# A change to a kernel

A Trainium2 kernel in Tile. Each change is traced through the code before it is run; then its result is given, and at the end why.

## The inputs

From the reference program:

~~~python
D_MODEL = 1024
BATCH = 1
SEQ = 512
DEPTH = 1
CTX_LEN = 256
GRID_W = 64
CHUNK = 64
N_DIR = 2
GLA_HEADS = 4
GLA_DK = 64
GLA_DV = 128
GLA_RANK = 16
GLA_TAU = 16.0
GLA_QK = GLA_HEADS * GLA_DK
GLA_V = GLA_HEADS * GLA_DV
GDN_HEADS = 4
GDN_DK = 128
GDN_DV = 128
GDN_QK = GDN_HEADS * GDN_DK
GDN_V = GDN_HEADS * GDN_DV
CONV_K = 3
CONV_CH = 2 * GDN_QK + GDN_V
EPS = 1e-6
SPLIT_SIZES = (GLA_QK, GLA_QK, GLA_V, GLA_V, N_DIR * GLA_RANK,
               GDN_QK, GDN_QK, GDN_V, GDN_V, N_DIR * GDN_HEADS, N_DIR * GDN_HEADS,
               2 * D_MODEL)
D_IN = sum(SPLIT_SIZES)
DEPTH_2 = 2
HEAD_DIM = 64
NSA_HEADS = 4
NSA_KV_HEADS = 1
CMP_LEN = 32
CMP_STRIDE = 16
CMP_HIDDEN = 128
SEL_BLOCK = 64
SEL_TOP = 16
NSA_WINDOW = 512
MLA_HEADS = 4
MLA_Q_RANK = 256
MLA_KV_RANK = 128
MLA_NOPE = 64
MLA_ROPE = 32
MLA_V = 64
ROPE_THETA = 10000.0
SWA_HEADS = 8
SWA_KV_HEADS = 1
SWA_WINDOW = 128
REL_BUCKETS = 32
REL_MAX_DIST = 512
N_BIAS_HEADS = NSA_HEADS + SWA_HEADS
NEG = -1e30
def setup_inputs(seed=0):
    out = dict(first_inputs(seed))
    for name, value in second_inputs(seed + 1).items():
        if name != "x":
            out[name + "_2"] = value
    return out
def setup_inputs(seed=0):
    import zlib
    import numpy as np
    out = dict(_drawn_inputs(seed))
    spreads = {}
    factors = {'c_ctx': 2.693,
     'gla_ub': 5.999,
     'gla_onorm': 4.464,
     'gdn_onorm': 4.427,
     'b_gate': 4.251,
     'mla_q_norm_2': 3.016,
     'swa_sinks_2': 6.147}
    for name, (base, spread) in spreads.items():
        noise = np.random.default_rng([zlib.crc32(name.encode()), seed]).standard_normal(out[name].shape)
        drawn = base * np.exp(spread * noise) if base else spread * noise
        out[name] = __import__('jax').numpy.asarray(drawn.astype(out[name].dtype))
    for name, factor in factors.items():
        out[name] = (out[name] * factor).astype(out[name].dtype)
    return out
~~~

## The kernel

This version passes the check below. Parts that the changes do not touch are left out, as marked.

~~~python
import math
from contextlib import ExitStack
from itertools import zip_longest
import numpy as np
import concourse.bass as bass
import concourse.tile as tile
from concourse import mybir
F32 = mybir.dt.float32
F32R = mybir.dt.float32r
I32 = mybir.dt.int32
AF = mybir.ActivationFunctionType
ALU = mybir.AluOpType
AX = mybir.AxisListType
PSUM = bass.MemoryType.PSUM
DRAM = bass.MemoryType.DRAM
P = 128
D = 1024
KT = D // P
T = 512
TC = 256
TA = T + TC
NT = T // P
NTC = TC // P
EPS = 1e-6
NEG = -1e30
X0 = TC
def const_tables():
    c = {}
    s, t = np.arange(P)[:, None], np.arange(64)[None, :]
    m = s % 64
    c["mx_f"] = np.where(t < m, 0.0, -NEG)
    c["mx_b"] = np.where(t > m, 0.0, -NEG)
    c["mn_f"] = np.where(m <= t, 0.0, NEG)
    c["mn_b"] = np.where(m >= t, 0.0, NEG)
    t = np.arange(P)[None, :]
    c["blk2"] = m // 32 == np.arange(2)[None]
    return {k: np.ascontiguousarray(v, np.float32) for k, v in c.items()}
def const_tables_gla():
    c = {}
    s, t = np.arange(P)[:, None], np.arange(P)[None, :]
    c["diag2"] = 2.0 * np.eye(P)
    for m in (64, 32, 16, 8, 4, 2, 1):
        c[f"gl{m}"] = (s // (2 * m) == t // (2 * m)) & (s // m != t // m)
    return {k: np.ascontiguousarray(v, np.float32) for k, v in c.items()}
def const_tables_tri():
    c = {}
    s, t = np.arange(P)[:, None], np.arange(P)[None, :]
    same = s // 64 == t // 64
    c["tri_f"] = same & (s <= t)
    c["tri_b"] = same & (s >= t)
    c["tri_a"] = same
    return {k: np.ascontiguousarray(v, np.float32) for k, v in c.items()}
def t5_bucket(d):
    d = np.maximum(d, 0)
    large = 16 + (np.log(np.maximum(d, 1).astype(np.float32) / np.float32(16))
                  / np.float32(math.log(512 / 16)) * np.float32(16)).astype(np.int32)
    return np.where(d < 16, d, np.minimum(large, 31))
# ... lines 58 to 79 left out
    return {k: np.ascontiguousarray(v, np.float32) for k, v in c.items()}, hot
def packed(tables):
    at, n = {}, 0
    for name, v in tables.items():
        at[name] = (n, v.shape[1])
        n += v.shape[1]
    return at, n
TABLES = (const_tables(), *const_tables_2(), const_tables_gla(), const_tables_tri())
BANKS = {
    "sb": "CC", "mm": "A", "sm": "EBBE", "cm0": "ACCC", "cm1": "CCC", "tr": "D", "f": "B", "b": "C", "o": "DD",
    "g": "EE", "st": "EBCCDE", "s": "B", "ot": "C", "oo": "DE", "nv": "AA", "nk": "DC", "nc": "BDACEE",
    "nq": "B", "ng": "AAACE", "lq": "A", "lk": "A", "gb": "AABBCCDE", "sq": "A", "mp": "BA", "gp": "A",
    "lx": "AE", "ly": "B", "gt": "BD", "fa": "A", "fb": "A", "fc": "A", "mt": "BBDD", "ga": "A", "sn": "BBE",
    "on": "C", "no": "D", "sc": "ED", "oc": "EAE", "sl": "B", "ol": "C", "lo": "AD", "ro": "ABBADEBB"
}
class K:
    def __init__(self, tc, ins, ctx):
        self.tc, self.nc, self.ins, self.ctx = tc, tc.nc, ins, ctx
        self.n = 0
        self.flip = 0
        self.split_on = "PVV"
        self.step = 256
        self.tables = {}
        self.turn = {}
    def pool(self, name, bufs=1, space=None, stack=None, side=None):
        kw = {} if space is None else {"space": space}
        if side:
            kw["side"] = side
        return (stack or self.ctx).enter_context(self.tc.tile_pool(name=name, bufs=bufs, **kw))
    def t(self, pool, shape, dt=F32, tag=None, bufs=None):
        self.n += 1
        kw = {} if bufs is None else {"bufs": bufs}
        return pool.tile(list(shape), dt, tag=tag or f"t{self.n}", name=f"{tag or 't'}_{self.n}", **kw)
    def one(self, stack, shape, dt=F32, side=None):
        self.n += 1
        return self.t(self.pool(f"p{self.n}", stack=stack, side=side), shape, dt)
    def ps(self, name="sm"):
        self.turn[name] = self.turn.get(name, -1) + 1
        tags = BANKS[name]
        tag = tags[self.turn[name] % len(tags)]
        return self.t(self.psum, [P, 512], F32, tag=tag, bufs=1 + (tag in "ABC"))
    def load_tables(self, which, stack=None, side=None, rows=P, t=None):
        at, n = packed(TABLES[which])
        if t is None:
            t = self.t(self.pool(f"tables{which}", stack=stack, side=side), [P, n], F32)
        self.nc.sync.dma_start(t[:rows], self.ins[f"const{which}"][:rows])
        self.tables.update({name: t[:, a:a + m] for name, (a, m) in at.items()})
    def const(self, name):
        return self.tables[name]
def mm(k, out, lhsT, rhs, start=True, stop=True, **kw):
    return k.nc.tensor.matmul(out, lhsT, rhs, start=start, stop=stop, **kw)
def tr(k, out, in_):
    return k.nc.tensor.transpose(out, in_, k.ident[:in_.shape[0], :in_.shape[0]])
def flat(ap):
    names = " ".join(f"d{i}" for i in range(len(ap.shape)))
    return ap.rearrange(f"{names} -> ({names})") if len(ap.shape) > 1 else ap
def bc(ap, shape):
    return ap.to_broadcast(shape)
def split(k, raw, hi, lo):
    k.nc.scalar.copy(hi, raw)
    k.flip += 1
    eng = k.nc.gpsimd if k.split_on[k.flip % len(k.split_on)] == "P" else k.nc.vector
    eng.tensor_tensor(lo, raw, hi.bitcast(F32), op=ALU.subtract)
class Weights:
    def __init__(self, k, src, pieces, kt=KT, width=P, home=None):
        w = src.rearrange("(kt p) n -> p kt n", p=P)
        self.per = max(1, 512 // width)
        self.tiles = []
        gaps, at0 = [], 0
        for at, n in sorted((at, n) for _, n, at in pieces) + [(width, 0)]:
            if at > at0:
                gaps.append((at0, at))
            at0 = at + n
        for k0 in range(0, kt, self.per):
            n = min(self.per, kt - k0)
            raw = k.t(k.wpool, [P, n, width], F32, tag="wraw", bufs=k.w_bufs)
            hi, lo = home[k0 // self.per] if home else [k.t(k.wpool, [P, n, width], F32R, tag=tag, bufs=k.w_bufs)
                                                        for tag in ("whi", "wlo")]
            for g0, g1 in gaps:
                k.nc.gpsimd.memset(raw[:, :, g0:g1], 0.0)
            for col, m, at in pieces:
                k.nc.sync.dma_start(raw[:, :, at:at + m], w[:, k0:k0 + n, col:col + m])
            split(k, raw, hi, lo)
            self.tiles.append((hi, lo))
    def __call__(self, kt, c0, n):
        return [x[:, kt % self.per, c0:c0 + n] for x in self.tiles[kt // self.per]]
def three(k, out, a, b, first, last):
    (ahi, alo), (bhi, blo) = a, b
    mm(k, out, ahi, bhi, start=first, stop=False)
    mm(k, out, ahi, blo, start=False, stop=False)
    mm(k, out, alo, bhi, start=False, stop=last)
def project(k, w, h, n=T, c0=0, tag="mm", step=None):
    ps = k.ps(tag)
    h = [x if isinstance(x, list) else [x[:, kt] for kt in range(x.shape[1])] for x in h]
    m = len(h[0])
    step = step or k.step
    for a in range(0, n, step):
        b = min(a + step, n)
        for kt in range(m):
            three(k, ps[:, a:b], w(kt, c0, P), [x[kt][:, a:b] for x in h], kt == 0, kt == m - 1)
    return ps[:, :n]
def by_tokens(k, w, h, tt, n, ps):
    for kt in range(KT):
        three(k, ps[:, :n], [x[:, kt, tt * P:tt * P + P] for x in h], w(kt, 0, n), kt == 0, kt == KT - 1)
    return ps[:, :n]
def power(k, out, x, scale, eps):
    nc = k.nc
    nc.vector.tensor_scalar(out, x, scale, eps, op0=ALU.mult, op1=ALU.add)
    nc.gpsimd.tensor_tensor(out, out, k.mhalf[:out.shape[0], :out.shape[1]], op=ALU.pow)
def rms_rows(k, pool, x, n, tag):
    nc = k.nc
    junk = k.t(pool, [P, n], F32, tag="junk", bufs=2)
    ss = k.t(pool, [P, 1], F32, tag=tag + "ss", bufs=4)
    nc.scalar.activation(junk, x, AF.Square, accum_out=ss)
    r = k.t(pool, [P, 1], F32, tag=tag + "r", bufs=4)
    power(k, r, ss, 1.0 / n, EPS)
    return r
def setup(k):
    nc = k.nc
    k.cpool = k.pool("consts")
    k.dram = k.pool("dram", space=DRAM)
    k.psum = k.pool("psum", space=PSUM)
    k.wpool = k.pool("w")
    k.w_bufs = 4
    k.ident = k.t(k.cpool, [P, P], F32)
    k.mhalf = k.t(k.cpool, [P, 32], F32)
    nc.vector.memset(k.mhalf, -0.5)
    k.ones = k.t(k.cpool, [P, P], F32)
    nc.vector.memset(k.ones, 1.0)
def load_vectors(k, stack):
    nc, ins, pool = k.nc, k.ins, k.cpool
    first = [("c", "c", 8), ("c_ctx", "c_ctx", 8)]
    rows = [("b_mod", "b_mod", 24), ("norm_g", "norm_g", 8),
            ("b_gate", "b_gate", 16), ("gla_ub", "gla_ub", 4),
            ("q_norm", "mla_q_norm_2", 4), ("kv_norm", "mla_kv_norm_2", 2),
            ("gla_onorm", "gla_onorm", 1), ("gdn_onorm", "gdn_onorm", 1)]
    k.vec = {}
    tmp = k.pool("vec", stack=stack, side="right")
    def columns(names, queue):
        total = sum(n for _, _, n in names)
        st = k.t(tmp, [P, P])
        out = k.t(pool, [P, total])
        a = 0
        for name, src, n in names:
            queue.dma_start(st[a:a + n], flat(ins[src]).rearrange("(b p) -> b p", p=P))
            k.vec[name] = out[:, a:a + n]
            a += n
        ps = k.ps("st")
        tr(k, ps[:, :total], st[:total])
        nc.vector.tensor_copy(out, ps[:, :total])
        return out
    nc.scalar.dma_start(k.ident, ins["ident"])
    k.vec["cc"] = columns(first, nc.scalar)
    yield
    k.conv = columns([("conv", "gdn_conv", 108)], nc.gpsimd).rearrange("p (a b) -> p a b", b=12)
    columns(rows, nc.gpsimd)
    k.bgate2 = k.t(pool, [P, 16])
    nc.vector.tensor_scalar(k.bgate2, k.vec["b_gate"], 0.5, None, op0=ALU.mult)
    yield
def modulate(k, hx, hc, lhs, tab, tri, room):
    nc, ins = k.nc, k.ins
    V, A, G = nc.vector, nc.scalar, nc.gpsimd
    room = [r.rearrange("p a b c -> p (a b c)")[:, i:i + D] for r in room for i in range(0, r[0].size(), D)]
    with ExitStack() as es:
        vectors = load_vectors(k, es)
        next(vectors)
        pre = k.pool("pre", stack=es, side="right")
        xres = k.t(pre, [P, NT, D], F32)
        cres = k.t(pre, [P, NTC, D], F32)
        for dst, src, n in ((cres, ins["ctx"][0], NTC), (xres, ins["x"][0], NT)):
            for a in range(0, n, 2):
                nc.scalar.dma_start(dst[:, a:a + 2], src[a * P:(a + 2) * P].rearrange("(t p) d -> p t d", p=P))
        xT = k.t(pre, [P, KT, T], F32)
        cT = k.t(pre, [P, KT, TC], F32)
        sc = k.t(pre, [P, 16], F32)
        A.activation(sc, k.vec["cc"], AF.Tanh, scale=0.5)
        V.scalar_tensor_tensor(sc, sc, 1.0, k.vec["cc"], op0=ALU.add, op1=ALU.mult)
        wide = k.t(pre, [P, KT, 32], F32)
        G.memset(wide, 0.0)
        V.tensor_scalar(wide[:, :, 0:2], sc.rearrange("p (v kt) -> p kt v", v=2), 0.5, None, op0=ALU.mult)
        G.tensor_copy(lhs, wide[:, :, 0:2])
        next(vectors)
        mod = [(k.ps("mm")) for _ in range(2)]
        for j in range(2):
            for kt in range(0, KT, 2):
                for u in range(2):
                    w = room[(8 * j + kt + u) % len(room)].rearrange("p (a n) -> p a n", a=2)
                    c = u * D + 512 * j
                    nc.sync.dma_start(w, ins["w_mod"][0, kt * P:(kt + 2) * P, c:c + 512].rearrange("(a p) n -> p a n", p=P))
                    for a in range(2):
                        mm(k, mod[j][32 * u:32 * u + 32], wide[:, kt + a], w[:, a], kt + a == 0, kt + a == KT - 1)
        k.load_tables(4, t=tri)
        k.load_tables(0, t=tab)
        for src, n, dst in ((cres, NTC, cT), (xres, NT, xT)):
            for tt in range(n):
                r = rms_rows(k, pre, src[:, tt], D, "x")
                V.tensor_scalar(src[:, tt], src[:, tt], r, None, op0=ALU.mult)
            for kt in range(KT):
                ps = k.ps("st")
                for tt in range(n):
                    tr(k, ps[:, tt * P:(tt + 1) * P], src[:, tt, kt * P:(kt + 1) * P])
                (V.tensor_copy if kt % 2 else A.copy)(dst[:, kt], ps[:, :n * P])
        for j in range(2):
            modsb = k.t(pre, [64, 512], F32)
            V.tensor_copy(modsb, mod[j][:64])
            ps = k.ps("st")
            for b in range(4):
                tr(k, ps[:, b * 64:(b + 1) * 64], modsb[:, b * P:(b + 1) * P])
            half = ps[:, :256].rearrange("p (b u r) -> p u b r", b=4, u=2)
            bmod = k.vec["b_mod"][:, :16].rearrange("p (u b) -> p u b", u=2)[:, :, 4 * j:4 * j + 4]
            cols = k.t(pre, [P, 2, 2, 4], F32)
            for v in range(2):
                V.tensor_tensor(cols[:, v], half[:, :, :, v], bmod, op=ALU.add)
                V.scalar_tensor_tensor(cols[:, v, 1], cols[:, v, 1], 1.0, k.vec["norm_g"][:, 4 * j:4 * j + 4],
                                       op0=ALU.add, op1=ALU.mult)
            for v, src, (hi, lo) in ((1, cT, hc), (0, xT, hx)):
                for b in range(4):
                    kt = 4 * j + b
                    shift, scale = (cols[:, v, u, b:b + 1] for u in range(2))
                    A.activation(hi[:, kt], src[:, kt], AF.Identity, scale=scale, bias=shift)
                    V.tensor_scalar(src[:, kt], src[:, kt], scale, shift, op0=ALU.mult, op1=ALU.add)
                    (G if v or b == 3 else V).tensor_tensor(lo[:, kt], src[:, kt], hi[:, kt].bitcast(F32), op=ALU.subtract)
def silu2(k, out, x, tmp=None):
    tmp = out if tmp is None else tmp
    k.nc.scalar.activation(tmp, x, AF.Tanh, scale=0.5)
    k.nc.vector.scalar_tensor_tensor(out, tmp, 1.0, x, op0=ALU.add, op1=ALU.mult)
def first_block(k, es):
    spill = {n: k.t(k.dram, [m, P, T], F32) for n, m in (("ma", 8), ("bg", 4), ("mb", 8))}
    spill["gt"] = k.t(k.dram, [2, 512], F32)
    win = k.ins["w_in"][0]
    em = ExitStack()
    with ExitStack() as e0:
        rq = k.t(k.cpool, [P, NT, 4], F32)
        op = k.pool("o", stack=e0, side="right")
        with ExitStack() as e1:
            hx = [k.one(e1, [P, KT, T], F32R) for _ in range(2)]
            big = k.pool("fb", stack=e1)
            tab = k.t(big, [P, packed(TABLES[0])[1]])
            s = {"kn": k.t(big, [P, 6, 4, P], F32), "v": k.t(big, [P, 6, 4, P], F32),
                 "kc": k.t(big, [P, 4, TC], F32), "kq": k.t(big, [P, 4, 8, P], F32), "rq": rq}
            oa = k.t(op, [P, NT, 4, P], F32, tag="o", bufs=1)
            with ExitStack() as e2:
                hc = [k.one(e2, [P, KT, TC], F32R) for _ in range(2)]
                tri = k.one(e2, [P, 3 * P])
                lhs = k.t(big, [P, KT, 2], F32)
                modulate(k, hx, hc, lhs, tab, tri, [s[n] for n in ("kn", "v", "kq")])
                with ExitStack() as e3:
                    bias_rows(k, e3)
                cp = k.pool("conv", stack=e2)
                with ExitStack() as e3:
                    k.load_tables(3, e3, side="right")
                    lp = k.pool("gla", stack=e3, side="right")
                    gates = small_block(k, big, lp, win, hx, hc)
                    gla(k, lp, win, hx, hc, gates, oa, 0)
                    convs(k, cp, win, hx, hc, 0, s)
                    gla(k, lp, win, hx, hc, gates, oa, 1)
                convs(k, cp, win, hx, hc, 1, s)
            gp = k.pool("gdnp", stack=e0, side="right")
            gc = k.pool("gdnc", stack=e1, side="right")
            fp = k.pool("fill", stack=e1)
            ya = [k.one(e1, [P, 4, T], F32R) for _ in range(2)]
            k.split_on = "VP"
            gla_out(k, fp, win, hx, oa, ya)
            ob = k.t(op, [P, NT, 4, P], F32, tag="o", bufs=1)
            Ls = [k.t(gp, [P, 4, 6, 64], F32, tag="L", bufs=2) for _ in range(2)]
            AT = [gdn_scores(k, gp, gates, pp, s, Ls) for pp in range(2)]
            TT = [gdn_inverses(k, gp, gc, gates, d, Ls[d]) for d in range(2)]
            gdn_chains(k, gp, gc, gates, s, TT, AT, ob)
            gdn_gates(k, fp, win, hx, spill)
            yb = gdn_gated(k, gp, gc, ob, rq, spill)
            fillers(k, fp, win, hx, lhs, ya, spill)
        k.h = [k.one(es, [P, KT, T], F32R) for _ in range(2)]
        x = k.t(k.pool("x", stack=es), [P, NT, D], F32)
        k.lpool = k.pool("layer", stack=es)
        k.nc.sync.dma_start(x, k.ins["x"][0].rearrange("(t p) d -> p t d", p=P))
        k.split_on = "V"
        finish = merge(k, em, yb, spill, x)
    finish()
    k.split_on = "PV"
    em.close()
    return x
def residual_gate(k, pool, lhs, spill):
    nc = k.nc
    ps = k.ps("mm")
    for kt in range(KT):
        for j in range(2):
            w = k.t(k.wpool, [P, 512], F32, tag="wraw", bufs=k.w_bufs)
            nc.sync.dma_start(w, k.ins["w_mod"][0, kt * P:(kt + 1) * P, 2 * D + 512 * j:2 * D + 512 * j + 512])
            mm(k, ps[32 * j:32 * j + 2], lhs[:, kt], w, kt == 0, kt == KT - 1)
    y, bias = (k.t(pool, [P, T], F32, tag="fill", bufs=2) for _ in range(2))
    for j in range(2):
        nc.sync.dma_start(bias[32 * j:32 * j + 1], k.ins["b_mod"][0:1, 2 * D + 512 * j:2 * D + 512 * j + 512])
        nc.vector.tensor_tensor(y[32 * j:32 * j + 1], ps[32 * j:32 * j + 1], bias[32 * j:32 * j + 1], op=ALU.add)
        nc.sync.dma_start(spill["gt"][j:j + 1], y[32 * j:32 * j + 1])
def gdn_gates(k, pool, win, hx, spill):
    nc = k.nc
    for b in range(4):
        y = k.t(pool, [P, T], F32, tag="fill", bufs=2)
        silu2(k, y, project(k, Weights(k, win, [(3104 + P * b, P, 0)]), hx, T, tag="fa"))
        nc.sync.dma_start(spill["bg"][b], y)
def fillers(k, pool, win, hx, lhs, ya, spill):
    nc = k.nc
    for b in range(16):
        if b == 12:
            residual_gate(k, pool, lhs, spill)
        y = k.t(pool, [P, T], F32, tag="fill", bufs=2)
        ps = project(k, Weights(k, win, [(3632 + P * b, P, 0)]), hx, T, tag="fb")
        nc.scalar.activation(y, ps, AF.Tanh, bias=k.bgate2[:, b:b + 1], scale=0.5)
        if b < 8:
            if b % 2 == 0:
                w = Weights(k, k.ins["w_gla_out"][0], [(P * b, 256, 0)], kt=4, width=256)
            ps = project(k, w, ya, T, b % 2 * P, tag="fc")
            nc.vector.scalar_tensor_tensor(y, y, 1.0, ps, op0=ALU.add, op1=ALU.mult)
            nc.sync.dma_start(spill["ma"][b], y)
        else:
            nc.sync.dma_start(spill["mb"][b - 8], y)
def rows_out(k, mT, src, home, done, after=None):
    w = Weights(k, src, [(0, 512, 0)], width=512)
    ps = [k.ps("ro") for _ in range(NT)]
    for tt in range(NT):
        by_tokens(k, w, mT, tt, 512, ps[tt])
    w = Weights(k, src, [(512, 512, 0)], width=512, home=[[x[:, None] for x in h] for h in home])
    for tt in range(NT):
        done(tt, 0, ps[tt])
    for tt in range(NT + 1):
        if tt < NT:
            ps = k.ps("ro")
            by_tokens(k, w, mT, tt, 512, ps)
        if tt and after:
            after(tt - 1)
        if tt < NT:
            done(tt, 512, ps)
def gdn_gated(k, pool, small, ob, rq, spill):
    nc = k.nc
    V, A, G = nc.vector, nc.scalar, nc.gpsimd
    out = {}
    for half in (1, 0):
        hi = k.t(pool, [P, 1536], F32R, tag="L", bufs=2)[:, :D].rearrange("p (h n) -> p h n", h=4)
        lo = k.t(pool, [P, 4, 256], F32R, tag=("lt", "X")[half], bufs=1)
        ys = k.t(pool, [P, 6, 256], F32, tag=("TT", "row")[half], bufs=2 - half)[:, :4]
        nc.sync.dma_start(ys, spill["bg"][:, :, 256 * half:256 * half + 256].rearrange("h p n -> p h n"))
        for i in (2, 3) if half else (1, 0):
            ss, r2 = (k.t(small, [P, 4], F32, tag=tag, bufs=2) for tag in ("oss", "or2"))
            V.tensor_tensor(r2, rq[:, i], rq[:, i], op=ALU.mult)
            for h in range(4):
                junk = k.t(small, [P, 256], F32, tag="Y", bufs=2)[:, :P]
                A.activation(junk, ob[:, i, h], AF.Square, accum_out=ss[:, h:h + 1])
            V.tensor_tensor(ss, ss, r2, op=ALU.mult)
            power(k, ss, ss, 1.0 / P, EPS)
            V.tensor_tensor(ss, ss, rq[:, i], op=ALU.mult)
            V.tensor_tensor(ob[:, i], ob[:, i], bc(ss[:, :, None], [P, 4, P]), op=ALU.mult)
        for pp in range(2):
            heads = slice(2 * pp, 2 * pp + 2)
            ps = k.ps("mt")
            for n in range(4):
                tr(k, ps[:, n * P:(n + 1) * P], ob[:, 2 * half + n % 2, 2 * pp + n // 2])
            y4, p4 = (x.rearrange("p (n u j) -> p n u j", u=2, j=64)
                      for x in (ys[:, heads].rearrange("p h n -> p (h n)"), ps))
            for u in range(2):
                V.scalar_tensor_tensor(y4[:, :, u], p4[:, :, 1 - u], k.vec["gdn_onorm"][:, 0:1], y4[:, :, u],
                                       op0=ALU.mult, op1=ALU.mult)
            split(k, ys[:, heads], hi[:, heads], lo[:, heads])
        out[half] = hi, lo
    return out
def merge(k, es, yb, spill, x):
    nc, ins = k.nc, k.ins
    V, A, G = nc.vector, nc.scalar, nc.gpsimd
    mT = k.h
    gt, fg = (k.one(es, [P, D]) for _ in range(2))
    pool = k.pool("merge", stack=es)
    nc.scalar.dma_start(gt, flat(spill["gt"]).partition_broadcast(P))
    nc.scalar.dma_start(fg, ins["final_g"].partition_broadcast(P))
    norm_pre = vector_row(k, "norm_pre_2", 0)
    for half in (1, 0):
        ns = slice(256 * half, 256 * half + 256)
        for b in range(0, KT, 2):
            w = Weights(k, ins["w_gdn_out"][0], [(P * b, 256, 0)], kt=4, width=256)
            g, m = (k.t(pool, [P, 2, 256], F32, tag=tag, bufs=4) for tag in "gm")
            nc.sync.dma_start(g, spill["mb"][b:b + 2, :, ns].rearrange("b p n -> p b n"))
            nc.sync.dma_start(m, spill["ma"][b:b + 2, :, ns].rearrange("b p n -> p b n"))
            ps = k.ps("mp").rearrange("p (b n) -> p b n", b=2)
            for u in range(2):
                for kt in range(4):
                    three(k, ps[:, u], w(kt, u * P, P), [y[:, kt] for y in yb[half]], kt == 0, kt == 3)
            V.scalar_tensor_tensor(g, g, 1.0, ps, op0=ALU.add, op1=ALU.mult)
            G.tensor_tensor(m, m, g, op=ALU.add)
            split(k, m, mT[0][:, b:b + 2, ns], mT[1][:, b:b + 2, ns])
    def finish():
        wr = k.pool("wr", stack=es, side="right")
        home = [[k.t(wr, [P, T], F32R) for _ in range(2)] for _ in range(KT)]
        sq = k.t(pool, [P, NT, 2], F32)
        def done(tt, c, ps):
            t = k.t(pool, [P, T], F32, tag="g", bufs=4)
            V.scalar_tensor_tensor(t, ps, 0.25, gt[:, c:c + T], op0=ALU.mult, op1=ALU.mult)
            xs = x[:, tt, c:c + T]
            (V if c else G).tensor_tensor(xs, xs, t, op=ALU.add)
            A.activation(t, xs, AF.Square, accum_out=sq[:, tt, c // T:c // T + 1])
            if c:
                r = k.t(pool, [P, 1], F32, tag="mr", bufs=4)
                V.tensor_reduce(r, sq[:, tt], op=ALU.add, axis=AX.X)
                power(k, r, r, 1.0 / D, EPS)
                V.scalar_tensor_tensor(x[:, tt], x[:, tt], r, fg, op0=ALU.mult, op1=ALU.mult)
        rows_out(k, mT, ins["w_o"][0], home, done, lambda tt: to_features(k, x, norm_pre, k.h, tt))
    return finish
def gla_out(k, pool, win, hx, oa, ya):
    nc = k.nc
    V, A, G = nc.vector, nc.scalar, nc.gpsimd
# ... lines 487 to 493 left out
    for h in range(4):
        y = k.t(pool, [P, T], F32, tag="fill", bufs=2)
        silu2(k, y, project(k, Weights(k, win, [(1024 + P * h, P, 0)]), hx, T, tag="gp"))
        ps = k.ps("gt")
        for i in range(NT):
            tr(k, ps[:, i * P:(i + 1) * P], oa[:, i, h])
        V.scalar_tensor_tensor(y, ps, k.vec["gla_onorm"][:, 0:1], y, op0=ALU.mult, op1=ALU.mult)
        split(k, y, ya[0][:, h], ya[1][:, h])
def softplus_tail(k, u, e):
    nc = k.nc
    for a, b in zip(u, e):
        nc.vector.scalar_tensor_tensor(b, a, -1.0, a, op0=ALU.mult, op1=ALU.max)
    for b in e:
        nc.scalar.activation(b, b, AF.Exp, scale=-1.0)
    for b in e:
        nc.scalar.activation(b, b, AF.Ln, bias=1.0)
def small_block(k, pool, lpool, win, hx, hc):
    nc, ins = k.nc, k.ins
    V, A, G = nc.vector, nc.scalar, nc.gpsimd
# ... lines 513 to 528 left out
    ps = k.ps()
    pv = ps[:, :6 * 48].rearrange("p (t c) -> p t c", c=48)
    for t in range(6):
        tr(k, pv[:, t], sm[:, t * P:(t + 1) * P])
    beta = k.t(pool, [P, 6, 8], F32)
    A.activation(beta, pv[:, :, 32:40], AF.Tanh, scale=0.5)
    V.tensor_scalar(beta, beta, 0.5, 0.5, op0=ALU.mult, op1=ALU.add)
# ... lines 536 to 540 left out
    V.scalar_tensor_tensor(u, u, 0.0, e, op0=ALU.max, op1=ALU.add)
# ... lines 542 to 544 left out
    ps = k.ps()
# ... lines 546 to 558 left out
    V.tensor_tensor(ekl, tot, gam, op=ALU.subtract)
    V.tensor_scalar(ekl, ekl, 0.0, None, op0=ALU.min)
# ... lines 561 to 575 left out
    for a, n in ((0, 4), (4, 2)):
        ps = k.ps()
        for t in range(n):
            tr(k, ps[:8, t * P:(t + 1) * P], gam[:, a + t])
        V.tensor_copy(gT[:, a * P:(a + n) * P], ps[:8, :n * P])
    g["rows"] = k.t(k.dram, [2, 8, 6, 64], F32)
# ... lines 582 to 584 left out
def gla(k, pool, win, hx, hc, g, oa, b):
    nc, ins = k.nc, k.ins
    V, A, G = nc.vector, nc.scalar, nc.gpsimd
# ... lines 588 to 597 left out
    for d in range(2):
        V.scalar_tensor_tensor(gg[d], gg[d], 0.0, cum[d], op0=ALU.min, op1=ALU.subtract)
        for t in range(6):
            ts = slice(t * P, (t + 1) * P)
            V.tensor_tensor_scan(cum[d][:, ts], k.ones, gg[d][:, ts], 0.0, op0=ALU.mult, op1=ALU.add)
        V.tensor_copy(tot[d], cum[d].rearrange("p (t i) -> p t i", i=P)[:, :, P - 1])
# ... lines 604 to 619 left out
    for d in range(2):
# ... lines 621 to 629 left out
        tiles = (0, 1, 2, 3, 4) if d == 0 else (1, 0, 5, 4, 3)
        for a, ts in ((0, (0, 1)), (1, sorted(tiles[2:]))):
            ps = k.ps()
            for j, t in enumerate(ts):
                tr(k, ps[:, j * P:(j + 1) * P], e[:, t * P:(t + 1) * P])
            A.copy(ht[:, ts[0]:ts[0] + len(ts)].rearrange("p t i -> p (t i)"), ps[:, :len(ts) * P])
        kh.append((ht, tiles))
# ... lines 637 to 642 left out
    for d in range(2):
        ht, tiles = kh[d]
        part = slice(64 * d, 64 * d + 64)
        order = (0, 1, 2, 3) if d == 0 else (3, 2, 1, 0)
        prev = None
        for j, t in enumerate(tiles):
            ps = k.ps()
            out = s0 if j == 0 else st[:, order[j - 1]]
            for h in range(2):
                mm(k, ps[part, h * P:(h + 1) * P], ht[:, t, 64 * h:64 * h + 64], v[:, t, h])
            if prev is None:
                A.copy(out[part].rearrange("p h e -> p (h e)"), ps[part, :2 * P])
            else:
                for h in range(2):
                    V.scalar_tensor_tensor(out[part, h], prev[part, h], ebl[part, h, t:t + 1],
                                           ps[part, h * P:(h + 1) * P], op0=ALU.mult, op1=ALU.add)
            prev = out
    qe = k.t(pool, [P, 2, T], F32, tag="aqe", bufs=1)
    for d in range(2):
# ... lines 662 to 668 left out
        for h in range(2):
            hs = slice(64 * h, 64 * h + 64)
            V.tensor_tensor(qe[64 * d:64 * d + 64, h], qT[hs], e[hs], op=ALU.mult)
    att = k.t(pool, [P, NT, 2, P], F32, tag="att", bufs=1)
    for m in (0, 64, 32, 16, 8, 4, 2, 1):
# ... lines 674 to 697 left out
        for h in range(2):
            ps = k.ps()
            hs = slice(64 * h, 64 * h + 64)
            for i in range(NT):
                mm(k, ps[:, i * P:(i + 1) * P], km[hs, i * P:(i + 1) * P], qm[hs, i * P:(i + 1) * P])
# ... lines 703 to 708 left out
        ps = k.ps()
# ... lines 710 to 714 left out
def conv_block(k, pool, win, hx, hc, blk, y, out, bank):
    nc = k.nc
    V, A, G = nc.vector, nc.scalar, nc.gpsimd
# ... lines 718 to 737 left out
    ps = project(k, w, hx, T, tag=bank).rearrange("p (r c) -> p r c", c=64)
    A.copy(pad[:, 1:9, 1:65], ps)
    def tap(j):
        return pad[:, j // 3:j // 3 + 8, j % 3:j % 3 + 64], k.conv[:, j, blk:blk + 1]
    acc = y[:, -T:].rearrange("p (r c) -> p r c", c=64)
    part = k.t(pool, [P, T], F32, tag="th", bufs=1).rearrange("p (r c) -> p r c", c=64)
    A.activation(acc, ps, AF.Copy, scale=tap(4)[1])
    for n, j in enumerate((0, 1, 2)):
        src, c = tap(j)
        if n == 0:
            G.tensor_scalar(part, src, c, 0.0, op0=ALU.mult, op1=ALU.add)
        else:
            one = k.t(pool, [P, T], F32, tag="tap", bufs=1).rearrange("p (r c) -> p r c", c=64)
            if n == 1:
                A.activation(one, src, AF.Copy, scale=c)
            else:
                G.tensor_scalar(one, src, c, 0.0, op0=ALU.mult, op1=ALU.add)
            G.tensor_tensor(part, part, one, op=ALU.add)
    for j in (3, 5, 6, 7, 8):
        src, c = tap(j)
        V.scalar_tensor_tensor(acc, src, c, acc, op0=ALU.mult, op1=ALU.add)
    V.tensor_tensor(acc, acc, part, op=ALU.add)
    a, b = y[:, -T:], k.t(pool, [P, T], F32, tag="th", bufs=1)
    if out is not None:
        a, b = (z.rearrange("p (t i) -> p t i", i=P) for z in (a, b))
    silu2(k, a if out is None else out, a, b)
def by_tile(ap):
    return ap.rearrange("p (t a) (b j) -> p t (a b) j", a=2, b=2)
def convs(k, pool, win, hx, hc, pp, s):
    nc = k.nc
    V, A, G = nc.vector, nc.scalar, nc.gpsimd
    kn, v, kc, kq, rq = (s[n] for n in ("kn", "v", "kc", "kq", "rq"))
    for hd in (2 * pp, 2 * pp + 1):
# ... lines 771 to 773 left out
        for a, n in ((0, 2), (2, 4)):
            ps = k.ps("tr")
            for t in range(n):
                tr(k, ps[:, t * P:(t + 1) * P], y[:, (a + t) * P:(a + t + 1) * P])
            for t in range(n):
                junk = k.t(pool, [P, NT, P], F32, tag="sq", bufs=1)[:, 0]
                A.activation(junk, ps[:, t * P:(t + 1) * P], AF.Square, accum_out=rk[:, a + t:a + t + 1])
            power(k, rk[:, a:a + n], rk[:, a:a + n], 1.0, 4 * EPS)
            V.tensor_tensor(kn[:, a:a + n, hd], ps[:, :n * P].rearrange("p (t d) -> p t d", d=P),
                            bc(rk[:, a:a + n, None], [P, n, P]), op=ALU.mult)
            ps = k.ps("tr")
            for t in range(n):
                tr(k, ps[:, t * P:(t + 1) * P], kn[:, a + t, hd])
            if a:
                A.copy(by_tile(kq[:, hd])[:, :, 0:4:3],
# ... lines 789 to 791 left out
    for hd in (2 * pp, 2 * pp + 1):
        y = k.t(pool, [P, TA], F32, tag="y", bufs=2)
        conv_block(k, pool, win, hx, hc, 8 + hd, y, None, f"cm{pp}")
        for a, n in ((0, 2), (2, 4)):
            ps = k.ps("tr")
            for t in range(n):
                tr(k, ps[:, t * P:(t + 1) * P], y[:, (a + t) * P:(a + t + 1) * P])
            A.activation(v[:, a:a + n, hd], ps[:, :n * P].rearrange("p (t d) -> p t d", d=P), AF.Copy, scale=0.5)
    for hd in (2 * pp, 2 * pp + 1):
        y = k.t(pool, [P, TA], F32, tag="y", bufs=2)
        q = by_tile(kq[:, hd])[:, :, 1:3].rearrange("p t u j -> p t (u j)")
        conv_block(k, pool, win, hx, None, hd, y[:, :T], q, f"cm{pp}")
        ps = k.ps("tr")
        sq = k.t(pool, [P, NT, P], F32, tag="sq", bufs=1)
        A.activation(sq, q, AF.Square)
# ... lines 807 to 813 left out
def gdn_scores(k, pool, g, pp, s, Ls):
    nc = k.nc
    V, A, G = nc.vector, nc.scalar, nc.gpsimd
    kc, kq = s["kc"], s["kq"]
    def part(u):
        return slice(64 * u, 64 * u + 64)
    hv = "p (h t j) -> p h t j"
    rows = k.t(pool, [P, 2, 2, 6, 64], F32, tag="row", bufs=1)
    for d in range(2):
        for u in range(2):
            nc.sync.dma_start(rows[part(u), d].rearrange("p h t j -> p (h t j)"),
                              flat(g["rows"][u, 4 * d + 2 * pp:4 * d + 2 * pp + 2]).partition_broadcast(64))
    KK = k.t(pool, [P, 2, 6, 64], F32, tag="KK", bufs=1)
    KQ = k.t(pool, [P, 2, 4, 64], F32, tag="KQ", bufs=1)
    tag = "g" if pp == 0 else "tr"
    ps = k.ps(tag)
    pv = ps[:, :256].rearrange(hv, h=2, t=2)
    for h in range(2):
        for c in range(4):
            kk = kc[:, 2 * pp + h, 64 * c:64 * c + 64]
            mm(k, pv[part(c % 2), h, c // 2], kk, kk)
    A.copy(KK[:, :, :2], pv)
    for tp in range(2):
        ps = k.ps(tag)
        pv = ps.rearrange(hv, h=2, t=2)
        for h in range(2):
            for t in range(2):
                for u in range(2):
                    c = kq[:, 2 * pp + h, 4 * tp + 2 * t + u]
                    mm(k, pv[part(u), h, t], c[:, 64 * u:64 * u + 64], c)
        for u in range(2):
            A.copy(KK[part(u), :, 2 + 2 * tp:4 + 2 * tp], pv[part(u), :, :, 64 * u:64 * u + 64])
            V.tensor_copy(KQ[part(u), :, 2 * tp:2 * tp + 2], pv[part(u), :, :, 64 - 64 * u:128 - 64 * u])
    AT = k.t(pool, [P, 2, 2, 4, 64], F32, tag="AT", bufs=2)
    def each(name, d):
        return bc(g[name][:, :, 4 * d + 2 * pp:4 * d + 2 * pp + 2].rearrange("p t h -> p h t")[:, :, :, None],
                  [P, 2, 6, 64])
    for d in range(2):
        row = rows[:, d]
        V.tensor_tensor(row, row, each("gam", d), op=ALU.subtract)
        L = Ls[d][:, 2 * pp:2 * pp + 2]
# ... lines 855 to 858 left out
        V.tensor_tensor(L, L, KK, op=ALU.mult)
# ... lines 860 to 863 left out
def gdn_inverses(k, pool, late, g, d, L):
    nc = k.nc
    V, A, G = nc.vector, nc.scalar, nc.gpsimd
    tags = ("g", "f") if d == 0 else ("tr", "g")
    at = [0]
    def ps_():
        at[0] += 1
        return k.ps(tags[at[0] % len(tags)])
    quarters = [slice(32 * q, 32 * q + 32) for q in range(4)]
    diag = k.t(late, [P, 32, 32], F32, tag="diag", bufs=1)
    G.memset(diag[:, 24:], 0.0)
    for q, ps in enumerate(quarters):
# ... lines 876 to 878 left out
    X = k.t(pool, [P, 32, 32], F32, tag="X", bufs=1)
# ... lines 880 to 897 left out
    TT = k.t(pool, [P, 4, 6, 64], F32, tag="TT", bufs=2)
# ... lines 899 to 903 left out
    for pp in range(2):
        yps, d2 = (ps_()[:, :384].rearrange("p (n j) -> p n j", j=32) for _ in range(2))
        Y = k.t(late, [P, 12, 32], F32, tag="Yt", bufs=2)
# ... lines 907 to 909 left out
        for ps in rows_j:
            A.mul(Y[ps], yps[ps], -1.0)
        for n in range(12):
            for u in range(2):
                mm(k, d2[rows_j[u], n], cmp[0][rows_j[u], 12 * pp + n], Y[rows_j[u], n])
        heads = slice(2 * pp, 2 * pp + 2)
        for ps in rows_j:
            V.tensor_tensor(TT[ps, heads, :, 32 * ib:32 * ib + 32], d2[ps].rearrange("p (h t) j -> p h t j", h=2),
                            bc(beta[ps, heads, :, None], [32, 2, 6, 32]), op=ALU.mult)
    return TT
def gdn_chains(k, early, pool, g, s, TTs, ATs, ob):
    nc = k.nc
    V, A, G = nc.vector, nc.scalar, nc.gpsimd
# ... lines 923 to 929 left out
    def two(ps):
        return ps[:, :2 * P].rearrange("p (h e) -> p h e", h=2)
    def chunk(pp, step, d, name):
        TT, AT = TTs[d], ATs[pp]
        heads = slice(2 * pp, 2 * pp + 2)
        c = order[name][step]
        tl, u = c // 2, c % 2
        xi = tl - 2
        part = slice(64 * u, 64 * u + 64)
        qpart = slice(64 - 64 * u, 128 - 64 * u)
        hh = slice(4 * d + 2 * pp, 4 * d + 2 * pp + 2)
        r, vn = (k.t(pool, [P, 2, P], F32, tag=f"{tag}{pp}{name}", bufs=1) for tag in "rv")
        Sn = turn[pp, name][step % 2]
        if step > 0:
            S = state[pp, name]
# ... lines 945 to 947 left out
            for h in range(2):
                if xi < 0:
                    mm(k, ps[part, h], kc[:, 2 * pp + h, c * 64:c * 64 + 64], S[:, h])
                else:
                    mm(k, ps[:, h], kq[:, 2 * pp + h, c - 4], S[:, h])
                yield
            for h in range(2):
                e = 4 * d + 2 * pp + h
                V.scalar_tensor_tensor(r[part, h], ps[part, h], g["neg"][part, tl, e:e + 1],
                                       v[part, tl, 2 * pp + h], op0=ALU.mult, op1=ALU.add)
            yield
            if xi >= 0:
# ... lines 960 to 971 left out
        ps = two(k.ps(name))
        for h in range(2):
            if step == 0:
                mm(k, ps[part, h], TT[part, 2 * pp + h, tl], v[part, tl, 2 * pp + h])
            else:
                mm(k, ps[part, h], TT[part, 2 * pp + h, tl], r[part, h])
            yield
        if step < 11:
            V.tensor_tensor(r[part], ps[part], bc(g["ekl"][part, tl, hh, None], [64, 2, P]), op=ALU.mult)
        if xi >= 0:
            A.copy(vn[part], ps[part])
        yield
        if step < 11:
            ps = two(k.ps(name))
            for h in range(2):
                mm(k, ps[:, h], kn[part, tl, 2 * pp + h], r[part, h])
            if step == 0:
                V.tensor_copy(Sn, ps)
# ... lines 990 to 993 left out
        if xi >= 0:
            ps = two(k.ps("o"))
            for h in range(2):
                mm(k, ps[qpart, h], AT[part, d, h, xi], vn[part, h])
                yield
            V.tensor_tensor(dst, dst, ps[qpart], op=ALU.add)
# ... lines 1000 to 1003 left out
def second_block(k, x, out):
    k.step = 512
    with ExitStack() as es:
        k.load_tables(1, es)
        bias, sbias = load_bias(k, k.pool("bias", stack=es))
        pool = k.pool("b2", stack=es)
        k.cmp = [k.t(pool, [P, P], F32) for _ in range(NT)]
        for t in k.cmp:
            k.nc.gpsimd.memset(t, 0.0)
        for l in range(2):
            layer(k, pool, l, x, bias, sbias, out if l == 1 else None)
def bias_rows(k, es):
# ... lines 1016 to 1022 left out
    ps = k.ps()
    tr(k, ps[:32, :12], rb)
    nc.vector.tensor_copy(lhs[:32], ps[:32, :12])
    k.bias_dram = []
    for name, h0, nh, width in (("hot", 0, 4, T), ("hots", 4, 8, 256)):
        n = width + P
        row = k.t(tp, [8, T + P], F32)
# ... lines 1030 to 1040 left out
def load_bias(k, pool):
    out = []
    for many, nh, width in k.bias_dram:
        t = k.t(pool, [P, nh, width], F32)
        k.nc.sync.dma_start(t, bass.AP(tensor=many.tensor, offset=many.offset + P - 1,
                                       ap=[[width + P - 1, P], [P * (width + P), nh], [1, width]]))
        out.append(t)
    return out
def vector_row(k, name, l):
    g = k.t(k.lpool, [P, D], F32, tag=name, bufs=1)
    k.nc.scalar.dma_start(g, k.ins[name][l].partition_broadcast(P))
    return g
def to_features(k, x, g, dst, tt):
# ... lines 1054 to 1059 left out
    for a in (0, 4):
        ps = k.ps("ot")
        for j in range(4):
            tr(k, ps[:, j * P:(j + 1) * P], xn[:, (a + j) * P:(a + j + 1) * P])
        ps = ps.rearrange("p (j t) -> p j t", t=P)
        hi, lo = (d[:, a:a + 4, tt * P:(tt + 1) * P] for d in dst)
        nc.scalar.copy(hi, ps)
        nc.vector.tensor_tensor(lo, ps, hi.bitcast(F32), op=ALU.subtract)
def layer(k, pool, l, x, bias, sbias, out):
    nc, ins = k.nc, k.ins
    V, A, G = nc.vector, nc.scalar, nc.gpsimd
# ... lines 1071 to 1077 left out
    norm_pre = None if out is not None else vector_row(k, "norm_pre_2", l + 1)
    for b in range(KT):
        split(k, mix[b], h[0][:, b], h[1][:, b])
    home = [[], []]
    for n, tag, at in ((4, "aq", 0), (2, "kd", 0), (2, "kl", 0), (3, "cT", 1), (2, "cq", 1), (2, "wq", 1), (1, "wkv", 1)):
# ... lines 1083 to 1087 left out
    def done(tt, c, ps):
        V.tensor_tensor(u[tt][:, c:c + T], ps, norm_post[:, c:c + T], op=ALU.mult)
        junk = k.t(pool, [P, T], F32, tag="X", bufs=7)
        A.activation(junk, ps, AF.Square, accum_out=sq[:, tt, c // T:c // T + 1])
        if c:
            ss = k.t(pool, [P, 1], F32, tag="ss", bufs=4)
            V.tensor_reduce(ss, sq[:, tt], op=ALU.add, axis=AX.X)
            power(k, ss, ss, 1.0 / D, 4 * EPS)
            V.scalar_tensor_tensor(x[:, tt], u[tt], ss, x[:, tt], op0=ALU.mult, op1=ALU.add)
            if out is not None:
                nc.sync.dma_start(out[tt * P:(tt + 1) * P], x[:, tt])
    rows_out(k, h, ins["w_out_2"][l], home, done,
             None if out is not None else lambda tt: to_features(k, x, norm_pre, h, tt))
def rotated(k, pool, ps):
    V = k.nc.vector
    rope = k.const("rope")
    a, b = (k.t(pool, [P, T], F32, tag="w2k", bufs=2)[:96] for _ in range(2))
    V.tensor_tensor(a[64:], ps[64:96], rope[64:96], op=ALU.mult)
    V.tensor_tensor(b[64:], ps[96:], rope[96:], op=ALU.mult)
    V.tensor_tensor(a[64:], a[64:], b[64:], op=ALU.add)
    return a
def compress(k, pool, l, kv):
    nc, ins = k.nc, k.ins
    V, A, G = nc.vector, nc.scalar, nc.gpsimd
    pos = k.t(pool, [32, P], F32, tag="hid", bufs=2)
    nc.scalar.dma_start(pos, flat(ins["cmp_pos_2"][l]).rearrange("(r p) -> r p", p=P))
    ps = k.ps("oc")
    tr(k, ps[:, :32], pos)
    pT = k.t(pool, [P, 2, 16], F32, tag="posT", bufs=1)
    V.tensor_copy(pT.rearrange("p w i -> p (w i)"), ps[:, :32])
# ... lines 1118 to 1138 left out
    for w in range(2):
        y = k.t(pool, [32, P], F32, tag="hid", bufs=2)[:31]
        silu2(k, y, hid[64 * w:64 * w + 31, :P])
        ps = k.ps("oc")
        tr(k, ps[:, :31], y)
        t = k.t(pool, [P, 31], F32, tag="hidT", bufs=2)
        V.tensor_scalar(t, ps[:, :31], 0.5, None, op0=ALU.mult)
        hT.append(t)
    kc = k.t(pool, [P, 31], F32, tag="kc", bufs=1)
    ps = k.ps("sc")
# ... lines 1149 to 1152 left out
    ps = k.ps("sc")
# ... lines 1154 to 1157 left out
def gate_block(k, win, h, blk, mix):
    w = Weights(k, win, [(1708 + P * blk, P, 0)])
    silu2(k, mix[blk], project(k, w, h, tag="gb"))
def gated(k, blk, o, mix):
    k.nc.vector.tensor_tensor(mix[blk], mix[blk], o, op=ALU.mult)
def stacked(k, dst, ps, u, scale):
    a, b = (slice(64 * v, 64 * v + 64) for v in (u, 1 - u))
    k.nc.scalar.activation(dst[a], ps[a], AF.Copy, scale=scale)
    k.nc.vector.scalar_tensor_tensor(dst[b], ps[a], scale, dst[a].bitcast(F32), op0=ALU.mult, op1=ALU.subtract)
def doubled(k, hi, lo, ps, u):
    a, b = (slice(64 * v, 64 * v + 64) for v in (u, 1 - u))
    for c in (a, b):
        k.nc.scalar.copy(hi[c], ps[a])
    for c in (a, b):
        k.nc.vector.tensor_tensor(lo[c], ps[a], hi[a].bitcast(F32), op=ALU.subtract)
def scores(k, pool, pairs, mask, scale, first, acc, tag="s"):
    n = pairs[0][1].shape[1]
    ps = k.ps(tag)
    for j, (qT, kT) in enumerate(pairs):
        mm(k, ps[:, :n], qT, kT, j == 0, j == len(pairs) - 1)
    X = k.t(pool, [P, T], F32, tag="X", bufs=7)
    k.nc.vector.tensor_tensor_reduce(X[:, :n], ps[:, :n], mask, scale=-scale, scalar=first, op0=ALU.add,
                                     op1=ALU.min, accum_out=acc)
    return X[:, :n]
def soft(k, X, acc, total):
    k.nc.scalar.activation(X, X, AF.Exp, bias=acc, scale=-1.0, accum_out=total)
def turned(k, pool, X, norm, tag="ot"):
    k.nc.vector.tensor_scalar(X, X, norm, None, op0=ALU.mult)
    n = X.shape[1] // P
    ps = k.ps(tag)
    for j in range(n):
        tr(k, ps[:, j * P:(j + 1) * P], X[:, j * P:(j + 1) * P])
    pt = k.t(pool, [P, T], F32, tag="pt", bufs=4)
    k.nc.scalar.copy(pt[:, :n * P], ps[:, :n * P])
    return [pt[:, j * P:(j + 1) * P] for j in range(n)]
def products(k, o, qs, terms):
    for j in range(len(terms[0])):
        for u in range(2):
            v, p = terms[u][j]
            mm(k, o[64 * u:64 * u + 64, qs], v, p, j == 0, j == len(terms[u]) - 1)
def nsa(k, pool, l, win, h, bias, mix):
    nc, ins = k.nc, k.ins
    V, A, G = nc.vector, nc.scalar, nc.gpsimd
# ... lines 1201 to 1205 left out
    ps = project(k, Weights(k, win, [(384, 64, 0), (512, 64, 64)]), h, tag="nk")
# ... lines 1207 to 1212 left out
        ps = project(k, Weights(k, win, [(P * b, P, 0)]), h, tag="nq")
# ... lines 1214 to 1217 left out
    ps = k.ps("ot")
    pv = ps[:, :NT * 76].rearrange("p (t c) -> p t c", c=76)
    for tt in range(NT):
        tr(k, pv[:, tt], cg[:76, tt * P:(tt + 1) * P])
    k.cv = k.t(pool, [P, NT, 64], F32, tag="cv", bufs=1)
    V.tensor_copy(k.cv, pv[:, :, :64])
    gate = k.t(pool, [P, NT, 12], F32, tag="gate", bufs=1)
    A.activation(gate, pv[:, :, 64:], AF.Tanh, scale=0.5)
    V.tensor_scalar(gate, gate, 0.5, 0.5, op0=ALU.mult, op1=ALU.add)
    for b in range(2):
        gate_block(k, win, h, b, mix)
        o = k.ps("no")
        for i in range(NT):
            qs = slice(i * P, (i + 1) * P)
            n = min(31, 7 + 8 * i)
            c0 = 415 - P * i
            ks = slice(0, (i + 1) * P)
            Xs, norms = [], []
            for u in range(2):
# ... lines 1237 to 1241 left out
                X = k.cmp[i][:, 64 * u:64 * u + 64]
# ... lines 1243 to 1257 left out
            ps = k.ps("on")
            tr(k, ps[:, :P], k.cmp[i])
            pc = k.t(pool, [P, P], F32, tag="pc", bufs=2)
            A.copy(pc, ps[:, :P])
# ... lines 1262 to 1268 left out
def latent(k, pool, l, win, h, mix):
    nc, ins = k.nc, k.ins
    V, A, G = nc.vector, nc.scalar, nc.gpsimd
# ... lines 1272 to 1285 left out
    for u in range(3):
        ps = k.ps("ot")
        for tt in range(NT):
            tr(k, ps[:, tt * P:(tt + 1) * P], ckv[:, tt] if u == 2 else cq[:, tt, u * P:(u + 1) * P])
        g = k.vec["kv_norm"][:, l:l + 1] if u == 2 else k.vec["q_norm"][:, 2 * l + u:2 * l + u + 1]
        A.activation(cT[:, u], ps, AF.Copy, scale=g)
# ... lines 1292 to 1299 left out
    ps = project(k, Weights(k, win, [(1580, 64, 0), (1036, 32, 64), (1052, 16, 96), (1036, 16, 112)]), h, tag="lk")
# ... lines 1301 to 1304 left out
    for b in range(2):
# ... lines 1306 to 1321 left out
        ps = k.ps("ly")
# ... lines 1323 to 1326 left out
        for i in range(NT):
            qs = slice(i * P, (i + 1) * P)
            terms = []
            for u in range(2):
                mx = k.t(pool, [P, 1], F32, tag="mx", bufs=6)
                sm = k.t(pool, [P, 1], F32, tag="sum", bufs=6)
                X = scores(k, pool, [(qf[:, u, qs], kf[:, u, :(i + 1) * P])],
# ... lines 1334 to 1339 left out
def sliding(k, pool, l, win, h, sbias, mix):
    nc, ins = k.nc, k.ins
    V, A, G = nc.vector, nc.scalar, nc.gpsimd
# ... lines 1343 to 1345 left out
    for g in range(2):
        qs = [k.t(pool, [P, 2, T], F32R, tag=tag, bufs=1) for tag in ("sq", "kf")]
        for w in range(2):
# ... lines 1349 to 1351 left out
            gate_block(k, win, h, 4 + 2 * g + w, mix)
        heads = slice(4 * g, 4 * g + 4)
        for i in range(NT):
            if i % 2 == 0:
# ... lines 1356 to 1360 left out
            for w in range(2):
                for u in range(2):
                    n = 2 * w + u
                    ks = slice(j0 * P, (i + 1) * P)
                    t = slice(i * P, (i + 1) * P)
                    X = scores(k, pool, [(qs[w][:, u, t], k.ck[0][:, ks]), (qs[w][:, u, t], k.ck[1][:, ks])],
                               sbias[:, 4 * g + n, (P if i == 0 else 0):], 1.0, sink[:, 1, 4 * g + n:4 * g + n + 1],
# ... lines 1368 to 1375 left out
            for u in range(2):
                ps = k.ps("ot")
                for w in range(2):
                    X, n = Xs[2 * w + u], 2 * w + u
                    V.tensor_scalar(X, X, sm[:, n:n + 1], None, op0=ALU.mult)
                    for j in range(nj):
                        tr(k, ps[:, (nj * w + j) * P:(nj * w + j + 1) * P], X[:, j * P:(j + 1) * P])
                p = k.t(pool, [P, T], F32, tag="pt", bufs=4)
                m = 2 * nj * P
# ... lines 1385 to 1393 left out
_NAMES = ['x', 'c', 'ctx', 'c_ctx', 'w_mod', 'b_mod', 'norm_g', 'w_in', 'gla_up', 'gla_ub', 'gla_onorm',
# ... lines 1395 to 1397 left out
def extra_inputs():
    c = {f"const{i}": np.concatenate(list(t.values()), axis=1) for i, t in enumerate(TABLES)}
    return {"ident": np.eye(P, dtype=np.float32), **c}
def body(tc, ins, out):
    with ExitStack() as es:
        k = K(tc, ins, es)
        setup(k)
        x = first_block(k, es)
        second_block(k, x, out)
def kernel(**inputs):
# ... lines 1408 to 1412 left out
    ins = {n: nc.dram_tensor(n, a.shape, mybir.dt.from_np(a.dtype), kind="ExternalInput").ap()
           for n, a in arrays.items()}
    out = nc.dram_tensor("out", (1, T, D), F32, kind="ExternalOutput").ap()
# ... lines 1416 to 1420 left out
~~~

## The check

Each version is built for the chip and then run in the instruction-level simulator with its race detector on. The run must end, and the outputs must be finite and agree with the reference within bounds. A version can fail by a data race, a semaphore race, a deadlock, NaN or inf, wrong values, a read of memory that it has not written, or a refusal by the build. The simulator fills memory that was never written with NaN and refuses most reads of bytes that still belong to an earlier tile. Tile gives a tile its slot at its first write; tiles of one tag take their slots in the order in which the code first writes them, while other ready work may be reordered; a deadlock over slots is found when the kernel is built.

## Change 1, to the kernel above

~~~diff
--- before.py
+++ after.py
@@ -267,7 +267,9 @@
                     c = u * D + 512 * j
                     nc.sync.dma_start(w, ins["w_mod"][0, kt * P:(kt + 2) * P, c:c + 512].rearrange("(a p) n -> p a n", p=P))
                     for a in range(2):
-                        mm(k, mod[j][32 * u:32 * u + 32], wide[:, kt + a], w[:, a], kt + a == 0, kt + a == KT - 1)
+                        q = 64 * a + 32 * u
+                        mm(k, mod[j][q:q + 32], wide[:, kt + a], w[:, a], kt == 0, kt == KT - 2,
+                           tile_position=(0, q))
         k.load_tables(4, t=tri)
         k.load_tables(0, t=tab)
         for src, n, dst in ((cres, NTC, cT), (xres, NT, xT)):
@@ -279,12 +281,14 @@
                 for tt in range(n):
                     tr(k, ps[:, tt * P:(tt + 1) * P], src[:, tt, kt * P:(kt + 1) * P])
                 (V.tensor_copy if kt % 2 else A.copy)(dst[:, kt], ps[:, :n * P])
+        both = k.t(pre, [P, 64], F32)
+        V.tensor_tensor(both, k.ident[:, :64], k.ident[:, 64:], op=ALU.add)
         for j in range(2):
-            modsb = k.t(pre, [64, 512], F32)
-            V.tensor_copy(modsb, mod[j][:64])
+            modsb = k.t(pre, [P, 512], F32)
+            V.tensor_copy(modsb, mod[j])
             ps = k.ps("st")
             for b in range(4):
-                tr(k, ps[:, b * 64:(b + 1) * 64], modsb[:, b * P:(b + 1) * P])
+                mm(k, ps[:, b * 64:(b + 1) * 64], modsb[:, b * P:(b + 1) * P], both)
             half = ps[:, :256].rearrange("p (b u r) -> p u b r", b=4, u=2)
             bmod = k.vec["b_mod"][:, :16].rearrange("p (u b) -> p u b", u=2)[:, :, 4 * j:4 * j + 4]
             cols = k.t(pre, [P, 2, 2, 4], F32)
~~~

### Trace

1. Diff in order.
   - Hunk 1: the w_mod matmuls of `modulate` write `mod[j][q:q+32]` with `q = 64 * a + 32 * u`. Start and stop become `kt == 0` and `kt == KT - 2`, and `tile_position=(0, q)` is added. PSUM tag A is touched, one bank per `mod[j]`.
   - Hunk 2a: a new tile `both` [128, 64] in `pre` is filled by a VectorE add of the two halves of `k.ident`.
   - Hunk 2b: `modsb` grows from [64, 512] to [128, 512], and the copy takes the whole of `mod[j]`.
   - Hunk 2c: four transposes into `ps` of tag "st" become four matmuls of `modsb` slices with `both`.

2. Does the accumulation still cover every K tile? `for kt in range(0, KT, 2)` with KT = 8 gives kt = 0, 2, 4, 6.
   - At kt=0, a=0: u=0 writes rows 0–31 and u=1 rows 32–63 from `wide[:, 0]`. For a=1 they write rows 64–95 and 96–127 from `wide[:, 1]`. All carry start.
   - At kt=2 the K tiles are 2 and 3, with neither flag set.
   - At kt=6 they are 6 and 7, and `kt == KT - 2` is true, so stop is set.
   
   Each quadrant group thus has four members with one start and one stop. Rows 0–63 sum the even K tiles and rows 64–127 the odd ones.

3. Four groups are open at once in one bank: does one start destroy another's sum? The Trainium skill's PSUM page says that the zero region of a first matmul on trn2 is the bank times the 32-partition quadrants written. Each group here writes exactly one quadrant, because `wide[:, kt + a]` is [128, 32], so M = 32. The a=1 starts at kt=0 clear rows 64–95 (u=0) and rows 96–127 (u=1), each its own quadrant only. The groups are independent.

4. Are operands and tile position legal? lhsT starts at SBUF partition 0 with K=128, so the row position is 0. The output starts at q ∈ {0, 32, 64, 96}, so the column position is q. The skill's TensorE page requires precisely that agreement, at multiples of 32. `mm` forwards `**kw` to the matmul. The moving operand `w[:, a]` is [128, 512], and 512 fp32 columns fill one bank. Column tiles of one row position may write disjoint partitions of one bank at the same time; the restriction concerns different row tiles, and all four start at row 0.

5. Is any row of `mod[j]` read unwritten by `V.tensor_copy(modsb, mod[j])`? All four quadrants receive all 32 rows and all 512 columns. The stationary columns 2–31 are zeros from `G.memset(wide, 0.0)`, so rows such as 66–95 hold 0, not NaN. Tile tracks the matmul writes before this VectorE read.

6. Is `both` right and defined? `nc.scalar.dma_start(k.ident, ins["ident"])` is issued in `load_vectors` by `next(vectors)`, earlier in `modulate`; Tile orders the read behind it. `k.ident[:, :64] + k.ident[:, 64:]` gives 1 where s % 64 == n. Both inputs start at partition 0 in SBUF and have shape [128, 64], so the quadrant rule for two SBUF inputs is met. `both` is written once before the j loop and read by PE only.

7. Does the matmul reproduce the transposed layout? For block b, out[p, n] = Σ_s modsb[s, 128b + p]·both[s, n] = modsb[n, 128b+p] + modsb[64+n, 128b+p]. With n = 32u + r this adds the a=0 and a=1 parts of the same u and r. Written at columns 64b+32u+r, it matches `"p (b u r) -> p u b r", b=4, u=2`, so `half[:, :, :, v]` for v = 0, 1 holds the same sums as before. The last block, b=3, ends at column 256, the read limit. Only summation order changes, at fp32 rounding level.

8. Four matmuls with default start=True share the "st" bank: each clears bits but not data, each completes on its own 64 columns, and nothing accumulates afterwards. Shapes are K=128, M=128, N=64, all fp32 in SBUF.

9. Slots and space: the count of `k.ps("mm")` and `k.ps("st")` calls is unchanged, so the tag turns agree. `mod` holds A's two buffers as before, and "st" is "EBCCDE", without A. `modsb` keeps 2048 bytes per partition, since a 64-row tile already reserved all 128. `both` adds 256 bytes. A rough sum of visible tiles live in `modulate` is about 196,400 bytes against roughly 212,900 usable, so the margin exceeds 5 KiB even with small hidden gate tiles.

10. Neighbours: `lhs` is still copied from `wide`, and `residual_gate` reads it unchanged. The hidden lines elsewhere do not read `mod`, `modsb` or `both`, which are local.

11. Weighing: no fault was found. The riskiest new access is the full-height read of `mod[j]`, closed by `q = 64 * a + 32 * u` filling all four quadrants; next is the acceptance of column position 96, which agrees with the output's start. The forecast is a pass.

Verdict before the run: it passes the check (chance of passing: 92 in 100).

### Result

The version passed the check.

## Why change 1 passed

A near version failed with a data race:

~~~text
PsumBankConflict: PSUM bank conflict (core 0): PE WRITE(B_79_334) and the earlier PE WRITE(B_79_334) both use PSUM bank 2, partitions 0-31, and nothing orders them: the earlier instruction is PE instruction #64 and engine PE is only synchronized with PE instructions through #46. PSUM collision: two Tensor Engine matmuls from different row tiles (stationary operands at SBUF partitions 0 and 64, tiling mode 64x128) write the same PSUM bank quadrant (partitions 0-127 and 0-127) without ordering. The PE array runs different row tiles of one tiling mode concurrently; on trn2 this is NRT error 1004 (PSUM_COLLISION) at 4 or more fp32 columns per matmul and silently wrong sums at 1-2 columns.
[cut]
~~~

From that version to this one:

~~~diff
--- before.py
+++ after.py
@@ -282,4 +282,6 @@
                     tr(k, ps[:, tt * P:(tt + 1) * P], src[:, tt, kt * P:(kt + 1) * P])
                 (V.tensor_copy if kt % 2 else A.copy)(dst[:, kt], ps[:, :n * P])
+        both = k.t(pre, [P, 64], F32)
+        V.tensor_tensor(both, k.ident[:, :64], k.ident[:, 64:], op=ALU.add)
         for j in range(2):
             modsb = k.t(pre, [P, 512], F32)
@@ -287,8 +289,5 @@
             ps = k.ps("st")
             for b in range(4):
-                for a in range(2):
-                    part = slice(64 * a, 64 * a + 64)
-                    mm(k, ps[:, b * 64:(b + 1) * 64], modsb[part, b * P:(b + 1) * P], k.ident[part, part],
-                       a == 0, a == 1)
+                mm(k, ps[:, b * 64:(b + 1) * 64], modsb[:, b * P:(b + 1) * P], both)
             half = ps[:, :256].rearrange("p (b u r) -> p u b r", b=4, u=2)
             bmod = k.vec["b_mod"][:, :16].rearrange("p (u b) -> p u b", u=2)[:, :, 4 * j:4 * j + 4]
~~~

The place where this could most easily have broken is the fold of the two K halves. `mm(k, ps[:, b * 64:(b + 1) * 64], modsb[:, b * P:(b + 1) * P], both)` takes all 128 partitions as K, so a single row tile writes each output and `both` does the addition inside the array.

The near version added with two K=64 matmuls, `modsb[part, ...]` at partitions 0 and 64, into the same columns of one bank. Its message names that: "stationary operands at SBUF partitions 0 and 64, tiling mode 64x128", unordered writes of one bank quadrant. It names `B_79_334`. Three `columns` calls and 16 kt turns use "st" before the fold, so the first fold takes turn 19, and 19 % 6 = 1 is tag B in "EBCCDE". That fits j = 0.

The deciding rule is in the message and in the Trainium skill's PSUM page: different row tiles of one tiling mode must not write one bank quadrant unordered.

The accumulation hunk keeps to it as well: `q = 64 * a + 32 * u` changes only the column tile, and every operand starts at row 0 with K=128.

On a chip. No chip run of this version is shown, and a pass in the simulator leaves that open.

The trace in hindsight. Step 4 decided the accumulation by stating the row-tile restriction and "all four start at row 0". For the fold, step 8 records "K=128" and step 7 proves the sum, but neither links K=128 to the row-tile rule, which is what the near version broke. The byte sum of step 9 recounts to about 196,300, close to its figure, with hidden gate tiles a stated guess. The pass settles that the build accepts `tile_position=(0, q)` up to q = 96, and that four groups open in four quadrants of one bank give right values in the simulator.

To carry over. When a change sums partition halves with matmuls into one PSUM region, check the start partition and height of each stationary operand: K=64 pieces at partitions 0 and 64 are different row tiles of one tiling mode and, when nothing orders them, collide in one bank quadrant, while one K=128 matmul does not.
